# A change to a kernel

A Trainium2 kernel in raw Bass. Each change is traced through the code before it is run; then its result is given, and at the end why.

## The inputs

From the reference program:

~~~python
D_MODEL = 1024
BATCH = 1
SEQ = 512
DEPTH = 2
HEAD_DIM = 64
NSA_Q_HEADS = 6
NSA_KV_HEADS = 2
NSA_HPG = NSA_Q_HEADS // NSA_KV_HEADS
NSA_WIDTH = NSA_Q_HEADS * HEAD_DIM
N_BRANCH = 3
NSA_KV_COLS = N_BRANCH * 2 * NSA_KV_HEADS * HEAD_DIM
CMP_BLOCK = 32
CMP_STRIDE = 16
CMP_HIDDEN = 64
SEL_BLOCK = 64
SEL_TOP_N = 16
WINDOW = 512
FORCE_SCORE = 1.0e4
GLA_HEADS = 6
GLA_DK = 32
GLA_DV = 64
GLA_WIDTH = GLA_HEADS * GLA_DV
GLA_GATE_RANK = 16
GLA_GATE_NORM = 16.0
GLA_CHUNK = 64
POOL_WINDOWS = (2, 4, 8, 16)
POOL_GROUPS = 4
POOL_GROUP = 64
POOL_WIDTH = POOL_GROUPS * POOL_GROUP
MIX_WIDTH = NSA_WIDTH + GLA_WIDTH + POOL_WIDTH
SPLIT_SIZES = (NSA_WIDTH, NSA_KV_COLS, NSA_Q_HEADS * N_BRANCH,
               GLA_HEADS * GLA_DK, GLA_HEADS * GLA_DK, GLA_WIDTH, GLA_GATE_RANK, GLA_WIDTH,
               POOL_WIDTH)
P_IN = sum(SPLIT_SIZES)
D_FF = 4 * D_MODEL
ROPE_THETA = 500000.0
ROPE_DIM = HEAD_DIM // 4
Q_BLOCK = 128
SEL_Q_BLOCK = 32
LN_EPS = 1e-5
NA_QC = 16
def setup_inputs(seed=0):
    out = dict(first_inputs(seed))
    for name, value in second_inputs(seed + 1).items():
        if name != "x":
            out[name + "_2"] = value
    return out
def setup_inputs(seed=0):
    import zlib
    import numpy as np
    out = dict(_drawn_inputs(seed))
    spreads = {}
    factors = {'cmp_pos': 8.815,
     'gla_w_gate2': 2.931,
     'gla_b_gate': 8.0,
     'gla_norm_g': 22.282,
     'pool_scale': 25.904,
     'b_sink_2': 8.0}
    for name, (base, spread) in spreads.items():
        noise = np.random.default_rng([zlib.crc32(name.encode()), seed]).standard_normal(out[name].shape)
        drawn = base * np.exp(spread * noise) if base else spread * noise
        out[name] = __import__('jax').numpy.asarray(drawn.astype(out[name].dtype))
    for name, factor in factors.items():
        out[name] = (out[name] * factor).astype(out[name].dtype)
    return out
~~~

## The kernel

This version passes the check below. Parts that the changes do not touch are left out, as marked.

~~~python
from contextlib import ExitStack, contextmanager
import numpy as np
import concourse.bass as bass
from concourse import mybir
F32 = mybir.dt.float32
F32R = mybir.dt.float32r
ALU = mybir.AluOpType
ACT = mybir.ActivationFunctionType
AX = mybir.AxisListType
P = 128
S = 512
D = 1024
DC = D // P
QT = S // P
UNIT = 1024
DEPTH = 2
ALPHA = (2 * DEPTH) ** 0.25
# ... lines 18 to 24 left out
N_PROJ = 21
# ... lines 26 to 28 left out
V_LN = 0
V_RMS = 64
# ... lines 31 to 58 left out
    122: [("read_out", 1)], 123: [("read", 2)], 125: [("silu", 2)], 127: [("read_copy", 2)], 129: [("read_sq", 2)],
    132: [("read_norm", 2)], 135: [("read_out", 2)], 138: [("pools", 0)], 144: [("scores", 0)],
    147: [("values_in", 0)], 149: [("exps", (0, i)) for i in range(5)], 150: [("scores", 1)], 153: [("norm", 0)],
    155: [("values_in", 1)]}
# ... lines 63 to 70 stand in the diff
    return (0, 1, 4, 5, 7)[i] if i < 5 else (i + 1) % 2
def banks_embed(i):
    return (5, 0, 1, 4, 6, 5, 0, 1)[i]
EMB_BANKS = ((6, 7, 5, 0), (1, 4, 6, 7))
def together(width, lag=None):
# ... lines 76 to 78 left out
            order += [(t, k) for t in range(width)]
        if lag is not None and k >= lag:
            order.append((width, k - lag))
# ... lines 82 to 91 stand in the diff
    at, due = 0, []
    n = yield
    while True:
        out_ = []
        for _ in range(n):
            if at < n_tiles * 8 + 8 * part:
# ... lines 98 to 101 left out
                if at <= n_tiles * 8:
                    m, kc = order[at - 1] if at <= len(order) else divmod(at - 1, 8)
                    if kc == 7:
                        out_.append(("unit", m))
                        if turned(m):
                            due.append((m, at + (12 if at <= len(order) else 3)))
                else:
                    b = at - n_tiles * 8
                    if b % 8 == 0:
                        out_.append(("unit", n_tiles + b // 8 - 1))
# ... lines 112 to 117 left out
    at = moved = 0
# ... lines 119 to 125 left out
        for _ in range(n):
# ... lines 127 to 222 left out
class Count:
    def __init__(self, eng):
        self.eng, self.n, self.loops, self.homes = eng, {}, [], []
    def start(self, route):
        self.route, self.i = route, 0
        self.homes = []
    def peek(self):
        return self.route(self.i)
    def at(self, name, back=0, div=1, mult=1):
        v = (self.n.get(name, 0) // div - back) * mult
        for i, per in self.loops:
            k = per.get(name, 0) // div * mult
            if k:
                v = i * k + v
        return v
    def tick(self, name, k=1):
        self.n[name] = self.n.get(name, 0) + k
    def next_tile(self):
        self.b = b = self.peek()
        self.i += 1
        self.tick("tile")
        self.tick(f"used{b}")
        self.homes.append((b, self.n[f"used{b}"]))
        return b
    def skip_tiles(self, n):
        for _ in range(n):
            self.next_tile()
    def wait(self, sem, k=1):
        self.tick(sem.name, k)
        self.eng.wait_ge(sem, self.at(sem.name))
    @contextmanager
    def loop(self, rounds, **per):
        if rounds == 1:
            yield 0
            return
        start = dict(self.n)
        with self.eng.Fori(0, rounds) as i:
            self.loops.append((i, per))
            yield i
            self.loops.pop()
        did = {k: v - start.get(k, 0) for k, v in self.n.items() if v != start.get(k, 0)}
        assert did == per, f"one round adds {did}"
        for k, v in per.items():
            self.n[k] += v * (rounds - 1)
def build(nc, stream, x_t, p_t, small, vecs, tab1, tab_a, tab_b, consts, out):
    n_units = stream.shape[0]
    with ExitStack() as ctx:
        place = [16512]
        def at(name, shape, dt=F32, offset=None):
            size = int(np.prod(shape[1:])) * 4
            if offset is None:
                offset = place[0]
                place[0] += (size + 31) // 32 * 32
            return nc.alloc_sbuf_tensor_at(name, shape, dt, offset=offset)
        def sem(name):
            s = ctx.enter_context(nc.semaphore(name))
            return s
# ... lines 280 to 289 left out
        sq = [at(f"sq{i}", [P, S]) for i in range(2)]
        tmp = [at(f"tmp{i}", [P, S]) for i in range(2)]
        prod = [at(f"prod{i}", [P, S]) for i in range(2)]
        acc = at("acc", [P, S])
        rs = at("rs", [P, S])
        rs_in = at("rs_in", [P, S])
        ident = at("ident", [P, P])
        ones = at("ones", [P, P])
        vec = at("vec", [P, V_N])
        mix_at = place[0]
        mid = at("mid", [P, FF2C, 2, S], F32R)
# ... lines 301 to 361 left out
        bank = [ctx.enter_context(nc.psum_tensor(f"bank{i}", [P, S], F32)) for i in range(8)]
        raw_in = [sem(f"raw_in{i}") for i in range(4)]
        apart_in = sem("apart_in")
        hi_done = sem("hi_done")
        split_done = sem("split_done")
        unit_done = sem("unit_done")
        bank_free = [sem(f"bank_free{i}") for i in range(8)]
        relu_done = sem("relu_done")
        mid_hi, mid_ready = sem("mid_hi"), sem("mid_ready")
        sq_done, acc_done = sem("sq_done"), sem("acc_done")
# ... lines 372 to 377 stand in the diff
        part_made, h_ready = sem("part_made"), sem("h_ready")
        consts_in = sem("consts_in")
        h_in = [sem(f"h_in{i}") for i in range(4)]
# ... lines 381 to 440 left out
        def _(sp):
            c = Count(sp)
            for n in range(n_units):
# ... lines 444 to 448 left out
                if n >= 4:
                    held = max(u for u in range(n) if u not in APART and in_ring(u) == in_ring(n) - 4)
                    sp.wait_ge(unit_done, held + 1)
# ... lines 452 to 457 left out
        def _(pool):
            c = Count(pool)
            pool.dma_start(ident[:, :], consts[0]).then_inc(consts_in, 16)
            pool.dma_start(ones[:, :], consts[1]).then_inc(consts_in, 16)
# ... lines 462 to 465 left out
            def acc_read():
                k = c.n.get("stats", 0)
                if k:
                    pool.wait_ge(stat_done, k)
                c.tick("stats")
            def square_sums():
                acc_read()
                c.wait(pre_done)
                pool.memset(acc[:, :], 0.0).then_inc(acc_done, 1)
                c.wait(acc_done)
                for m in range(DC - 1):
                    c.wait(sq_done)
                    pool.tensor_tensor(acc[:, :], acc[:, :], sq[m % 2][:, :], ALU.add).then_inc(acc_done, 1)
                    c.wait(acc_done)
                c.tick("sq_done")
            def z_sums():
                acc_read()
                for m in range(DC - 1):
                    b = c.next_tile()
                    if m == 0:
                        pool.wait_ge(bank_free[b], c.at(f"used{b}"))
                    if m:
                        pool.wait_ge(bank_free[b], c.at(f"used{b}"))
                        pool.tensor_tensor(acc[:, :], h[:, 0, :] if m == 1 else acc[:, :], h[:, m, :],
# ... lines 490 to 495 stand in the diff
            def window_sums(k):
                a, b = acc[:, :], rs_in[:, :]
                src = proj[:, PU + k, :]
                cur, nxt, w, res = src, a, 1, {}
                for _ in range(2 + 2 * k):
                    pool.tensor_copy(nxt[:, 0:w], cur[:, 0:w])
                    link(pool.tensor_tensor(nxt[:, w:S], cur[:, w:S], cur[:, 0:S - w], ALU.add))
# ... lines 503 to 505 left out
                for e in range(2):
                    r = slice(e * HD, e * HD + HD)
                    ins = pool.tensor_tensor(win[r, :], res[(2, 4, 8, 16)[2 * k + e]][r, :],
                                             tb1[r, T_ICNT + k * S:T_ICNT + k * S + S], ALU.mult)
                link(ins)
                pool.tensor_tensor(src, win[:, :], src, ALU.subtract).then_inc(pooled, 1)
                c.wait(pooled)
            def first_mixers(order):
                c.start(banks_first)
                for stage, k in plan_n(order):
                    if stage == "unit" and k < N_PROJ:
                        b = c.next_tile()
                        if k in ROPED:
                            pool.wait_ge(bank_free[b], c.at(f"used{b}"))
# ... lines 520 to 523 left out
                            pool.tensor_tensor(ap, ap, rt, ALU.add).then_inc(rope_done, 1)
                        elif PU <= ORDER[k] < PU + 2:
                            pool.wait_ge(bank_free[b], c.at(f"used{b}"))
                            window_sums(ORDER[k] - PU)
                    elif stage == "part":
                        c.next_tile()
            def after(units_):
                pool.wait_ge(unit_done, units_)
            ffn, ple = 2 * FF2C + 3 * DC, 2 + DC
            u = 0
            for layer in range(DEPTH):
                if layer:
                    after(u)
                else:
                    pool.wait_ge(raw_in[1], 16)
                pool.dma_start(sm[:, SM_G2:], small[layer, :, SM_G2:]).then_inc(g2_in, 16)
                pool.dma_start(sm[:, 0:SM_G2], small[layer, :, 0:SM_G2]).then_inc(sm_in, 16)
                pool.dma_start(tb1[:, :], tab1).then_inc(tab_in, 16)
# ... lines 542 to 550 stand in the diff
                pool.wait_ge(bank_free[c.b], c.at(f"used{c.b}"))
                link(pool.tensor_tensor(rt, rt, sin, ALU.mult))
                pool.tensor_tensor(ap, ap, rt, ALU.add).then_inc(rotated, 1)
                c.tick("rope")
            def ropes_a():
                c.start(banks_mixer)
                for stage, k in plan_a():
                    if stage == "unit" and k < A_NEED:
                        c.next_tile()
                        if k % A_TILES < A_QK:
                            rope(aq[k // A_TILES % 2][:, k % A_TILES, :], tba[:, A_SIN:A_SIN + S])
                    elif stage == "part":
                        c.next_tile()
            def ropes_b():
                c.start(banks_mixer)
                for stage, k in plan_b():
                    if stage == "unit" and k < len(B_TILES):
                        c.next_tile()
# ... lines 569 to 572 left out
            for layer in range(DEPTH):
# ... lines 574 to 589 left out
                pool.wait_ge(sq_used, DC * (2 * DEPTH + 4 * layer + 3))
# ... lines 591 to 600 left out
        def _(pe):
# ... lines 602 to 607 left out
            def free_tile():
                b = c.next_tile()
                if c.n[f"used{b}"] > 1:
                    pe.wait_ge(bank_free[b], c.at(f"used{b}", back=1))
                return bank[b][:, :]
            def unit(dst, src, chunks, start, stop, ready=None):
                pe.wait_ge(split_done, c.at("unit") + 1)
                for j, kc in enumerate(chunks):
                    if ready is not None:
                        c.wait(ready)
                    mm = piece(dst, c.n.get("unit", 0), kc % 8 * P, src, kc, start and j == 0,
                               stop and j == len(chunks) - 1)
                mm.then_inc(unit_done, 1)
                c.tick("unit")
# ... lines 622 to 625 left out
            def tiles_of(n, src, spread=(range(8),), ready=None):
                for k in range(4):
                    tile(src, spread, *((ready,) if k == 0 else ()))
                with c.loop(n // 4 - 1, unit=4 * len(spread), **TILES4):
                    for k in range(4):
                        tile(src, spread)
            def first_tiles(order, summed=True, before=None):
                u, dst = c.n["unit"], {}
                for t, kc in order:
                    if t == 0:
                        if kc == 7 and summed:
                            pre_sum()
                        c.wait(x_ready)
                    if kc == 0:
                        if before is not None:
                            before(t)
                        dst[t] = free_tile()
                        pe.wait_ge(split_done, u + t + 1)
                    mm = piece(dst[t], u + t, kc * P, x, kc, kc == 0, kc == 7)
                    if kc == 7:
                        mm.then_inc(unit_done, 1)
                        c.tick("unit")
            def read_all():
                pe.wait_ge(bank_free[c.b], c.at(f"used{c.b}"))
                if c.n.get("pairs", 0):
                    pe.wait_ge(ot_ready, c.n["pairs"])
            def stat(added, n, last, made=None):
                c.wait(added, n)
                pe.matmul(bank[2][:, :], ones[:, :], acc[:, :], start=True, stop=False)
                if made is None:
                    read_all()
                else:
                    c.wait(made, DC)
                pe.matmul(bank[2][:, :], ones[:, :], last, start=False, stop=True).then_inc(stat_done, 1)
            def stat_z():
                stat(z_added, DC - 2, h[:, DC - 1, :])
            def stat_sq():
                stat(acc_done, DC, sq[1][:, :], sq_done)
            def stat_chunks():
                for k in range(DC):
                    c.wait(sq_made)
# ... lines 667 to 672 stand in the diff
                pe.matmul(bank[3][:, :], ones[:, :], acc[:, :], start=True, stop=True).then_inc(pre_done, 1)
            def turn(groups, banks=(4, 5)):
                for g in groups:
# ... lines 676 to 678 left out
                    for i, (dst, src) in enumerate(g):
# ... lines 680 to 682 left out
            def ds():
                for n in range(8):
                    t, half = n // 2, n % 2
                    r = slice(half * 64, half * 64 + 64)
                    for hh in range(6):
                        gi, q = hh // 4, hh % 4
                        mm = pe.matmul(bank[(2, 3, 6, 7)[half * 2 + gi]][q * 32:q * 32 + 32, n // 2 * HD:n // 2 * HD + HD],
# ... lines 690 to 713 left out
            def evicted(k):
                b, used = c.homes[k]
                if c.n[f"used{b}"] == used:
                    pe.wait_ge(bank_free[b], used)
# ... lines 718 to 813 left out
            def dense_n(layer, n, order):
# ... lines 815 to 832 left out
                if m < N_PROJ and j == 7 or m >= N_PROJ and n % 8 == 7:
                    mm.then_inc(unit_done, 1)
# ... lines 835 to 839 left out
            def rest_n(layer):
                for m in range(DC):
                    dst = free_tile()
                    for j in range(DC - N_PART):
                        kc, at_ = MIXED[N_PART + j], m * (DC - N_PART) + j
                        if at_ % 8 == 0:
                            pe.wait_ge(split_done, c.at("unit") + 1)
# ... lines 847 to 849 left out
                        if at_ % 8 == 7:
                            mm.then_inc(unit_done, 1)
# ... lines 852 to 855 left out
            for layer in range(DEPTH):
# ... lines 857 to 859 left out
                for stage, k in plan_n(order):
# ... lines 861 to 885 left out
                    elif stage == "read_norm":
# ... lines 887 to 889 left out
                        pe.matmul(bank[6][:, :], tb1[:, T_B64:T_B64 + P], sq[0][:, :], start=True, stop=True).then_inc(go_stat, 1)
# ... lines 891 to 902 left out
                    elif stage == "values":
                        values(layer, k)
                c.tick("pairs", 3)
# ... lines 906 to 925 stand in the diff
                for k in range(4):
                    tile(x)
                with c.loop(FF2C // 2 - 2, unit=4, **TILES4):
                    for k in range(4):
                        tile(x)
                tiles_of(8, mid, (range(0, 8), range(8, 16), range(16, FF2C)), ready=mid_ready)
            def dense(n, n_tiles, part, o, outs0):
                m, kc = BY_THREE[n] if n < len(BY_THREE) else divmod(n, 8)
# ... lines 934 to 939 left out
                if kc == 0:
                    free_tile()
# ... lines 942 to 950 left out
                if own and kc == 7 or not own and n % 8 == 7:
                    mm.then_inc(unit_done, 1)
# ... lines 953 to 955 left out
            def rest(part, n_chunks, o, outs0):
                for m in range(DC):
                    dst = free_tile()
                    for kc in range(part, n_chunks):
                        at_ = m * (n_chunks - part) + kc - part
                        if at_ % 8 == 0:
                            pe.wait_ge(split_done, c.at("unit") + 1)
# ... lines 963 to 965 left out
                    if at_ % 8 == 7:
                        mm.then_inc(unit_done, 1)
# ... lines 968 to 1078 left out
            for layer in range(DEPTH):
# ... lines 1080 to 1088 left out
                for n in range(2):
                    pe.wait_ge(split_done, c.n["unit"] + 1)
                    for j, b in enumerate(EMB_BANKS[n]):
                        pe.wait_ge(bank_free[b], c.n[f"used{b}"])
# ... lines 1093 to 1098 left out
                        else:
                            mm.then_inc(unit_done, 1)
# ... lines 1101 to 1104 left out
                first_tiles(GATED, before=lambda t: pe.wait_ge(emb_read, 8 * layer + 3 + t))
# ... lines 1106 to 1110 left out
        def _(act):
            c = Count(act)
            def split(k=1):
                for _ in range(k):
                    n = c.n.get("split", 0)
                    if n < n_units:
                        if n in APART:
                            c.wait(apart_in, 16)
                        else:
                            act.wait_ge(raw_in[in_ring(n) % 4], c.at("ring", back=-1, div=4, mult=16))
                            c.tick("ring")
                        act.activation(wh[n % 4][:, :], raw_of(n)[:, :], ACT.Copy).then_inc(hi_done, 1)
                        c.tick("split")
            def split_after(d, counts):
                split(counts[d] if d < len(counts) else 1)
# ... lines 1126 to 1128 left out
            def rstd(src, e, dst=rs):
                link(act.activation(dst[:, :], src, ACT.Ln, bias=eps[:, e:e + 1]))
                act.activation(dst[:, :], dst[:, :], ACT.Exp, scale=-0.5).then_inc(rstd_ready, 1)
            def square(k):
                n = c.n.get("sqm", 0)
                if n >= 2:
# ... lines 1135 to 1147 stand in the diff
                    if to_x:
                        act.activation(x[:, k, 0, :], prod[k % 2][:, :], ACT.Identity, bias=bias)
                        c.tick("affine")
# ... lines 1151 to 1156 stand in the diff
                square(k)
                if k == 1:
                    split()
            def unit_over():
                if c.n.get("begun", 0):
                    c.n["begun"] -= 1
# ... lines 1163 to 1171 stand in the diff
            def rms_pre(g, then=None):
                for k in range(DC):
                    pre_chunk(g, k, h_ready)
# ... lines 1175 to 1177 left out
            def rms_post():
                c.wait(stat_done)
                rstd(bank[2][:, :], 1)
            def tile_square(n):
                for k in range(n):
                    c.wait(unit_done)
                    if k < n - 1:
                        split()
                square_of(bank[c.next_tile()][:, :])
                split()
            def square_of(src):
                k = c.n.get("sqs", 0)
                act.wait_ge(acc_done, c.at("acc") + 1)
                act.activation(sq[k % 2][:, :], src, ACT.Square).then_inc(sq_done, 1)
# ... lines 1192 to 1207 left out
            for layer in range(DEPTH):
# ... lines 1209 to 1249 left out
                for stage, k in plan_n(BY_TWO if layer else []):
                    if stage == "unit":
                        c.wait(unit_done)
# ... lines 1253 to 1274 left out
                    elif stage == "read_sq":
                        c.wait(go_copied)
                        act.activation(sq[0][:, :], tmp[0][:, :], ACT.Square).then_inc(go_sq, 1)
# ... lines 1278 to 1301 left out
                        act.wait_ge(o_done, 12 * layer + 4 * k + 4)
                        act.activation(x[:, k, 0, :], bank[7][:, :], ACT.Copy).then_inc(ot_hi, 1)
                for k in range(DC - N_PART):
# ... lines 1305 to 1330 stand in the diff
                def two(i, counts=()):
                    for k in range(2):
                        unit_over()
                        b = c.next_tile()
                        split_after(2 * k, counts)
                        act.wait_ge(bank_free[b], c.at(f"used{b}"))
                        act.activation(tmp[k][:, :], tmp[k][:, :], ACT.Silu).then_inc(gate_made, 1)
                        c.wait(unit_done)
                        c.next_tile()
                        split_after(2 * k + 1, counts)
                        c.wait(pair_made)
                        act.activation(mid[:, i * 2 + k, 0, :], prod[k][:, :], ACT.Copy).then_inc(mid_hi, 1)
                c.start(banks_gated)
                two(0, AFTER_NORM)
                two(1)
                with c.loop(FF2C // 2 - 2, split=4, ring=4, unit_done=4, pair_made=2, **TILES4) as i:
# ... lines 1347 to 1356 left out
            def rest(n_units):
                for m in range(DC):
                    b = c.next_tile()
                    ended = (m + 1) * n_units % 8 == 0
                    if ended:
                        c.wait(unit_done)
                    act.wait_ge(bank_free[b], c.at(f"used{b}"))
# ... lines 1364 to 1436 left out
            for layer in range(DEPTH):
# ... lines 1438 to 1450 left out
                def emb_out(n, j):
                    if j < 3:
                        act.wait_ge(emb_made, 6 * layer + 3 * n + j + 1)
                    else:
                        c.wait(unit_done)
# ... lines 1456 to 1466 left out
                for k in range(DC):
# ... lines 1468 to 1470 left out
                    act.wait_ge(bank_free[b], c.at(f"used{b}"))
                    act.activation(tmp[k % 2][:, :], tmp[k % 2][:, :], ACT.Sigmoid).then_inc(gate_made, 1)
# ... lines 1473 to 1477 left out
                if layer < DEPTH - 1:
                    rms_pre(g + 64)
        @block.vector
        def _(dve):
            c = Count(dve)
            def split(k=1):
                for _ in range(k):
                    n = c.n.get("hi_done", 0)
                    if n < n_units:
                        c.wait(hi_done)
                        dve.tensor_tensor(low_of(n)[:, :], raw_of(n)[:, :], wh[n % 4][:, :].bitcast(F32),
                                          ALU.subtract).then_inc(split_done, 1)
            def split_after(d, counts):
                split(counts[d] if d < len(counts) else 1)
            def link(ins):
                ins.then_inc(dve_step, 1)
                c.wait(dve_step)
            def free(ins):
                ins.then_inc(bank_free[c.next_tile()], 1)
# ... lines 1497 to 1511 stand in the diff
                                             ALU.mult, ALU.mult).then_inc(normed, 1)
                scaled(0)
                scaled(1)
                for k in range(DC):
                    if k + 2 < DC:
# ... lines 1517 to 1526 stand in the diff
                                         x[:, k, 0, :].bitcast(F32), ALU.mult, ALU.subtract).then_inc(x_ready, 1)
                if k:
                    both = 2 if k == 1 else 1
                    c.wait(sq_made, both)
                    dve.tensor_tensor(acc[:, :], sq[0][:, :] if k == 1 else acc[:, :], sq[k % 2][:, :],
                                      ALU.add).then_inc(sq_used, both)
                    c.wait(sq_used, both)
                if k == 1:
                    split()
            def residual(g, pre=None, then=None):
                c.wait(rstd_ready)
                def part(k):
                    dve.scalar_tensor_tensor(prod[k % 2][:, :], y[:, k, :], vec[:, g + k:g + k + 1], rs[:, :],
                                             ALU.mult, ALU.mult).then_inc(part_made, 1)
                def add(k):
                    c.wait(part_made)
                    dve.tensor_tensor(h[:, k, :], h[:, k, :], prod[k % 2][:, :], ALU.add).then_inc(h_ready, 1)
                part(0)
                add(0)
# ... lines 1546 to 1557 left out
            def unit_over():
                if c.n.get("begun", 0):
                    c.n["begun"] -= 1
                else:
                    c.wait(unit_done)
            def begin():
                c.wait(unit_done)
                split()
                c.tick("begun")
                c.wait(rstd_ready)
# ... lines 1568 to 1570 left out
            def copy_tile_sq(dst, n):
                for k in range(n):
                    c.wait(unit_done)
# ... lines 1574 to 1583 left out
            def gate_sum(layer, i):
# ... lines 1585 to 1591 left out
                dve.tensor_tensor_scan(gt[0][0:w, i, :], tb1[0:w, T_RESET:T_RESET + S], tmp[i][0:w, :], 0.0,
                                       ALU.mult, ALU.add).then_inc(gk_done, 1)
            def settled():
                dve.wait_ge(bank_free[c.b], c.at(f"used{c.b}"))
            def decay(i):
# ... lines 1597 to 1605 left out
                dve.tensor_tensor(b3, last, b3, ALU.subtract).then_inc(gk_done, 1)
            def end(i):
                w, kc = ((128, GK), (64, GKX))[i]
                c.wait(gla_exp)
                ins = dve.tensor_tensor(proj[0:w, kc, :], proj[0:w, kc, :], gt[0][0:w, i, :], ALU.mult)
# ... lines 1611 to 1614 left out
            def states():
                link(dve.memset(st_gla[:, 0, :, :], 0.0))
                c.wait(ds_done)
                for n in range(7):
                    for gi, w in enumerate((128, 64)):
                        ins = dve.scalar_tensor_tensor(
# ... lines 1621 to 1625 left out
            def inside(t):
                c.wait(am_done)
                for hh in range(6):
                    ins = dve.scalar_tensor_tensor(
# ... lines 1630 to 1674 left out
            def read_copy():
                c.wait(go_done)
                dve.tensor_copy(tmp[0][0:64, :], bank[2][0:64, :])
                dve.tensor_copy(tmp[0][64:128, :], bank[3][64:128, :]).then_inc(go_copied, 1)
            def read_out(layer, cc):
# ... lines 1680 to 1684 left out
                dve.tensor_tensor(proj[:, GO + cc, :], tmp[1][:, :], prod[0][:, :], ALU.mult).then_inc(go_out, 1)
                c.wait(go_out)
            def scores(layer, s):
# ... lines 1688 to 1693 left out
                for b in range(2):
                    for g in range(2):
                        dve.tensor_tensor_reduce(
                            out=sc1[s % 2][:, g, b, 0:n], in0=bank[2 + 2 * b + g][:, 0:n], in1=caus, scale=1.0,
                            scalar=-3.0e38, op0=ALU.add, op1=ALU.max, accum_out=mx1[:, s % 3, g, b:b + 1]).then_inc(score_read, 1)
                        c.wait(score_read)
                dve.tensor_scalar(nm1[:, s % 3, :, :], mx1[:, s % 3, :, :], -0.125, None, ALU.mult).then_inc(max_ready, 1)
                if t == 0:
                    for g in range(2):
                        dve.tensor_tensor(scc[:, g, :], bank[4 + g][:, P:2 * P], tb1[:, T_CMP:T_CMP + P],
                                          ALU.add).then_inc(score_read, 1)
# ... lines 1705 to 1709 left out
                    dve.tensor_tensor(four, four, top, ALU.subtract).then_inc(cmax_ready, 1)
# ... lines 1711 to 1750 left out
            for layer in range(DEPTH):
                c.start(banks_first)
                for stage, k in plan_n(BY_TWO if layer else []):
                    if stage == "unit":
                        c.wait(unit_done)
# ... lines 1756 to 1809 left out
                    elif stage == "out_lo":
                        c.wait(ot_hi)
                        dve.tensor_tensor(x[:, k, 1, :], bank[7][:, :], x[:, k, 0, :].bitcast(F32),
                                          ALU.subtract).then_inc(ot_ready, 1)
                for m in range(DC):
                    blocks_ = range(m * (DC - N_PART), (m + 1) * (DC - N_PART))
                    ended = any(at_ % 8 == 7 for at_ in blocks_)
                    if ended:
                        c.wait(unit_done)
                    if blocks_[-1] % 8 != 7:
                        c.wait(part_done)
                    b = bank[c.peek()]
# ... lines 1822 to 1852 stand in the diff
                        scale_tile(tmp[k][:, :])
                        split_after(2 * k, counts)
                        scale_tile(prod[k][:, :])
                        split_after(2 * k + 1, counts)
                        dve.wait_ge(bank_free[c.b], c.at(f"used{c.b}"))
                        c.wait(gate_made)
                        dve.tensor_tensor(prod[k][:, :], tmp[k][:, :], prod[k][:, :], ALU.mult).then_inc(pair_made, 1)
                        c.wait(mid_hi)
                        lo_of(mid[:, i * 2 + k, 1, :], prod[k][:, :], mid[:, i * 2 + k, 0, :], mid_ready)
                c.start(banks_gated)
                two(0, AFTER_NORM)
                two(1)
                with c.loop(FF2C // 2 - 2, hi_done=4, unit_done=4, mid_hi=2, gate_made=2, **{"made mid_ready": 2}, **TILES4) as i:
# ... lines 1866 to 1870 left out
                with c.loop(2, hi_done=12, unit_done=12, sq_done=4, **TILES4) as i:
# ... lines 1872 to 1889 left out
            def rest(n_units):
                for m in range(DC):
                    if (m + 1) * n_units % 8:
                        c.wait(part_done)
                    else:
                        c.wait(unit_done)
# ... lines 1896 to 1899 left out
            def out_low(dst, src, hi, n):
                dve.wait_ge(o_hi, n + 1)
                dve.tensor_tensor(dst, src, hi.bitcast(F32), ALU.subtract).then_inc(o_lo, 1)
# ... lines 1903 to 2008 left out
            for layer in range(DEPTH):
# ... lines 2010 to 2020 left out
                def emb_splits(k):
                    if k in (2, 4):
                        c.wait(unit_done)
# ... lines 2024 to 2027 left out
                for k in range(DC):
# ... lines 2029 to 2032 left out
                    dve.tensor_tensor(y[:, k, :], tmp[k % 2][:, :], emb[:, k, :], ALU.mult).then_inc(sig_done, 1)
# ... lines 2034 to 2099 left out
        for half in range(2):
# ... lines 2101 to 2182 left out
~~~

## The check

Each version is built for the chip and then run in the instruction-level simulator with its race detector on. The run must end, and the outputs must be finite and agree with the reference within bounds. A version can fail by a data race, a semaphore race, a deadlock, NaN or inf, wrong values, a read of memory that it has not written, or a refusal by the build. The simulator fills memory that was never written with NaN and refuses most reads of bytes that still belong to an earlier tile.

## Change 1, to the kernel above

~~~diff
--- before.py
+++ after.py
@@ -63,8 +63,6 @@
 TILES4 = dict(tile=4, used0=1, used1=1, used4=1, used5=1)
 def banks_first(i):
     return (0, 1, 4)[i] if i < 3 else (i + 1) % 2
-def banks_up(i):
-    return (0, 1, 4, 5)[i % 4]
 def banks_gated(i):
     return (0, 1, 4, 5, 6, 0, 1, 4)[i] if i < 8 else (5, 0, 1, 4)[i % 4]
 def banks_mixer(i):
@@ -82,10 +80,10 @@
     return order
 BY_TWO, BY_THREE, GATED = together(2), together(3, 2), together(3, 4)
 AFTER_NORM, AFTER_EMBED = (0, 1, 0), (1, 1, 0, 1, 0)
-SECTIONS = [N_PROJ + DC + 8 * DC] * DEPTH
+SECTIONS = [N_PROJ + DC, 8 * DC] * DEPTH
 for mixer_units in (40, 20):
     SECTIONS += [2 * FF2C + 3 * DC, mixer_units, 2 * FF2C + 3 * DC, 2 + DC]
-APART = [sum(SECTIONS[:i]) + (6 if SECTIONS[i] == 2 + DC else 4) for i in range(DEPTH, len(SECTIONS))]
+APART = [sum(SECTIONS[:i]) + (6 if n == 2 + DC else 4) for i, n in enumerate(SECTIONS) if n != N_PROJ + DC]
 def in_ring(n):
     return n - sum(u < n for u in APART)
 def woven(n_tiles, part, turned, order):
@@ -372,6 +370,8 @@
         z_added = sem("z_added")
         gate_made, pair_made = sem("gate_made"), sem("pair_made")
         stat_done, pre_done = sem("stat_done"), sem("pre_done")
+        shift_made, shifted, moved_sq, spread_done, spread_made = (
+            sem("shift_made"), sem("shifted"), sem("moved_sq"), sem("spread_done"), sem("spread_made"))
         centred, sq_made, sq_used = sem("centred"), sem("sq_made"), sem("sq_used")
         rstd_ready, normed, affine = sem("rstd_ready"), sem("normed"), sem("affine")
         x_hi, x_ready = sem("x_hi"), sem("x_ready")
@@ -490,6 +490,30 @@
                                            ALU.add).then_inc(z_added, 1)
                         c.wait(z_added)
                 c.next_tile()
+            def moved_sums():
+                acc_read()
+                def add(m, first):
+                    pool.tensor_tensor(acc[:, :], h[:, 0, :] if first else acc[:, :], h[:, m, :], ALU.add).then_inc(z_added, 1)
+                    c.wait(z_added)
+                homes = [c.next_tile() for _ in range(DC)]
+                used = [u for _, u in c.homes[-DC:]]
+                for m in range(4):
+                    pool.wait_ge(bank_free[homes[m]], used[m])
+                    if m:
+                        add(m, m == 1)
+                c.wait(shift_made)
+                c.wait(shifted, DC)
+                for m in range(DC - 1):
+                    if m >= 5:
+                        pool.wait_ge(bank_free[homes[m]], used[m])
+                    c.wait(sq_made)
+                    if m:
+                        add(m, m == 1)
+                        pool.tensor_tensor(rs_in[:, :], sq[0][:, :] if m == 1 else rs_in[:, :], sq[m % 2][:, :],
+                                           ALU.add).then_inc(sq_used, 2 if m == 1 else 1)
+                        c.wait(sq_used, 2 if m == 1 else 1)
+                c.tick("sq_made")
+                c.tick("sq_used")
             def link(ins):
                 ins.then_inc(pool_step, 1)
                 c.wait(pool_step)
@@ -542,9 +566,11 @@
                 u += N_PROJ + DC + 8 * DC
                 first_mixers(BY_TWO if layer else [])
                 z_sums()
-                c.start(banks_up)
+                c.tick("sq_made", DC)
+                c.tick("sq_used", DC)
+                c.start(banks_gated)
                 c.skip_tiles(16 + DC + 16)
-                z_sums()
+                moved_sums()
             def rope(ap, sin):
                 k = c.n.get("rope", 0)
                 rt = prod[k % 2][:, :]
@@ -667,6 +693,25 @@
                     pe.matmul(bank[3][:, :], ones[:, :], sq[k % 2][:, :], start=k == 0,
                               stop=k == DC - 1).then_inc(sq_used, 1)
                 c.tick("sq_used", DC)
+            def last_tiles():
+                for m in range(DC):
+                    dst = free_tile()
+                    unit(dst, mid, range(0, 8), True, False, ready=mid_ready if m == 0 else None)
+                    if m == DC - 1:
+                        c.wait(shifted, DC)
+                        c.wait(z_added, DC - 2)
+                        pe.matmul(bank[2][:, :], ones[:, :], acc[:, :], start=True, stop=False)
+                        c.wait(sq_used, DC - 1)
+                        pe.matmul(bank[3][:, :], ones[:, :], rs_in[:, :], start=True, stop=False)
+                    unit(dst, mid, range(8, 16), False, True, ready=mid_ready if m == 0 else None)
+                    if m == 4:
+                        c.wait(z_added, 3)
+                        pe.matmul(bank[2][:, :], ones[:, :], acc[:, :], start=True, stop=True).then_inc(shift_made, 1)
+                read_all()
+                pe.matmul(bank[2][:, :], ones[:, :], h[:, DC - 1, :], start=False, stop=True).then_inc(stat_done, 1)
+                c.wait(sq_made, DC)
+                pe.matmul(bank[3][:, :], ones[:, :], sq[1][:, :], start=False, stop=True).then_inc(spread_done, 1)
+                c.tick("sq_used")
             def pre_sum():
                 c.tick("sq_made", DC)
                 c.wait(sq_used, DC)
@@ -906,20 +951,19 @@
                 rest_n(layer)
                 stat_z()
                 stat_chunks()
-                c.start(banks_up)
+                c.start(banks_gated)
                 for half in range(2):
                     if half == 0:
-                        first_tiles(BY_TWO, summed=False)
-                        for k in range(2):
+                        first_tiles(BY_THREE, summed=False)
+                        for k in range(4):
                             tile(x)
-                        with c.loop(3, unit=4, **TILES4):
+                        with c.loop(2, unit=4, **TILES4):
                             for k in range(4):
                                 tile(x)
+                        tiles_of(8, mid, (range(0, 8), range(8, 16)), ready=mid_ready)
                     else:
                         tiles_of(16, x)
-                    tiles_of(8, mid, (range(0, 8), range(8, 16)), ready=mid_ready)
-                stat_z()
-                stat_chunks()
+                        last_tiles()
             def ffn2():
                 c.start(banks_gated)
                 first_tiles(BY_THREE)
@@ -1135,13 +1179,21 @@
                     act.wait_ge(sq_used, n - 1)
                 act.activation(sq[k % 2][:, :], h[:, k, :], ACT.Square).then_inc(sq_made, 1)
                 c.tick("sqm")
-            def layer_norm(g, b, to_x, after=None):
+            def spread():
                 c.tick("stat_done")
                 for k in range(DC):
                     c.wait(centred)
                     square(k)
                 c.wait(sq_used, DC)
                 rstd(bank[3][:, :], 0)
+            def moved_spread():
+                c.wait(stat_done)
+                act.activation(tmp[0][:, :], bank[2][:, :], ACT.Square).then_inc(moved_sq, 1)
+                c.wait(spread_made)
+                rstd(rs[:, :], 0)
+                c.tick("sq_used", DC)
+                c.tick("centred", DC)
+            def layer_norm(g, b, to_x, after=None, wide=False):
                 for k in range(DC):
                     c.wait(normed)
                     bias = vec[:, b + k:b + k + 1]
@@ -1151,6 +1203,14 @@
                     act.activation(h[:, k, :], prod[k % 2][:, :], ACT.Identity, bias=bias).then_inc(affine, 1)
                     if after is not None:
                         after(k)
+                    if wide and k == 1:
+                        split()
+                if wide:
+                    begin()
+            def begin():
+                c.wait(unit_done)
+                split()
+                c.tick("begun")
             def pre_chunk(g, k, ready):
                 c.wait(ready)
                 act.activation(x[:, k, 0, :], h[:, k, :], ACT.Copy, scale=vec[:, g + k:g + k + 1]).then_inc(x_hi, 1)
@@ -1163,9 +1223,7 @@
                 else:
                     c.wait(unit_done)
             def pre_rstd():
-                c.wait(unit_done)
-                split()
-                c.tick("begun")
+                begin()
                 c.tick("sq_used", DC)
                 c.wait(pre_done)
                 rstd(bank[3][:, :], 1, rs_in)
@@ -1305,26 +1363,45 @@
                     c.wait(unit_done)
                     split()
                 c.skip_tiles(DC)
-                layer_norm(V_LN + 32 * layer, V_LN + 32 * layer + 8, True)
-                def up4(i):
+                spread()
+                layer_norm(V_LN + 32 * layer, V_LN + 32 * layer + 8, True, wide=True)
+                def up4(i, counts=()):
                     for k in range(4):
-                        c.wait(unit_done)
+                        unit_over()
                         b = c.next_tile()
                         act.activation(tmp[k % 2][:, :], bank[b][:, :], ACT.Relu).then_inc(relu_done, 1)
-                        split()
+                        split_after(k, counts)
                         act.wait_ge(bank_free[b], c.at(f"used{b}"))
                         act.activation(mid[:, i * 4 + k, 0, :], prod[k % 2][:, :], ACT.Copy).then_inc(mid_hi, 1)
-                c.start(banks_up)
-                for half in range(2):
-                    up4(0)
-                    with c.loop(3, split=4, ring=4, unit_done=4, **TILES4) as i:
-                        up4(i + 1)
-                    with c.loop(2, split=8, ring=8, unit_done=8, **TILES4):
-                        for k in range(4):
-                            for _ in range(2):
-                                c.wait(unit_done)
-                                split()
-                            c.next_tile()
+                c.start(banks_gated)
+                up4(0, AFTER_NORM)
+                up4(1)
+                with c.loop(2, split=4, ring=4, unit_done=4, **TILES4) as i:
+                    up4(i + 2)
+                with c.loop(2, split=8, ring=8, unit_done=8, **TILES4):
+                    for k in range(4):
+                        for _ in range(2):
+                            c.wait(unit_done)
+                            split()
+                        c.next_tile()
+                up4(0)
+                with c.loop(3, split=4, ring=4, unit_done=4, **TILES4) as i:
+                    up4(i + 1)
+                for m in range(DC):
+                    c.wait(unit_done)
+                    split()
+                    c.wait(unit_done)
+                    b = c.next_tile()
+                    if m >= 5:
+                        act.wait_ge(bank_free[b], c.at(f"used{b}"))
+                        square(m)
+                    split()
+                    if m == 4:
+                        for k in range(5):
+                            c.wait(shifted)
+                            square(k)
+                        c.tick("shifted", DC - 5)
+                moved_spread()
                 layer_norm(V_LN + 32 * layer + 16, V_LN + 32 * layer + 24, layer == 0,
                            None if layer == 0 else lambda k: pre_chunk(V_RMS, k, affine))
             def ffn2(embed=False):
@@ -1497,15 +1574,27 @@
             def lo_of(dst, src, hi, done):
                 dve.tensor_tensor(dst, src, hi.bitcast(F32), ALU.subtract).then_inc(done, 1)
                 c.tick(f"made {done.name}")
-            def layer_norm(g, to_x, after=None):
+            def layer_norm(g, to_x, after=None, wide=False, moved=False):
+                def centre(k):
+                    dve.tensor_tensor(h[:, k, :], h[:, k, :], bank[2][:, :], ALU.subtract).then_inc(centred, 1)
                 c.wait(stat_done)
-                for k in range(DC):
-                    dve.tensor_tensor(h[:, k, :], h[:, k, :], bank[2][:, :], ALU.subtract).then_inc(centred, 1)
-                c.wait(centred, DC)
+                if moved:
+                    c.wait(moved_sq)
+                for k in range(1 if moved else DC):
+                    centre(k)
+                if moved:
+                    c.wait(spread_done)
+                    dve.tensor_tensor(rs[:, :], bank[3][:, :], tmp[0][:, :], ALU.subtract).then_inc(spread_made, 1)
+                    for k in range(1, 4):
+                        centre(k)
+                else:
+                    c.wait(centred, DC)
                 c.tick("sq_made", DC)
                 c.tick("sq_used", DC)
                 c.wait(rstd_ready)
                 def scaled(k):
+                    if moved:
+                        c.wait(centred)
                     if k >= 2:
                         c.wait(affine)
                     dve.scalar_tensor_tensor(prod[k % 2][:, :], h[:, k, :], vec[:, g + k:g + k + 1], rs[:, :],
@@ -1517,10 +1606,18 @@
                         scaled(k + 2)
                     else:
                         c.wait(affine)
+                    if moved and k + 4 < DC:
+                        centre(k + 4)
                     if to_x:
                         lo_of(x[:, k, 1, :], h[:, k, :], x[:, k, 0, :], x_ready)
                     elif after is not None:
                         after(k)
+                    if wide and k == 1:
+                        split()
+                if wide:
+                    c.wait(unit_done)
+                    split()
+                    c.tick("begun")
             def low_part(g, k):
                 c.wait(x_hi)
                 dve.scalar_tensor_tensor(x[:, k, 1, :], h[:, k, :], vec[:, g + k:g + k + 1],
@@ -1822,31 +1919,49 @@
                     free(dve.tensor_tensor(h[:, m, :], h[:, m, :], b[:, :], ALU.add))
                     if ended:
                         split()
-                layer_norm(V_LN + 32 * layer, True)
-                def up4(i):
+                layer_norm(V_LN + 32 * layer, True, wide=True)
+                def up4(i, counts=()):
                     for k in range(4):
-                        c.wait(unit_done)
+                        unit_over()
                         c.wait(relu_done)
                         b = bank[c.peek()]
                         free(dve.tensor_tensor(prod[k % 2][:, :], tmp[k % 2][:, :], b[:, :], ALU.mult))
-                        split()
+                        split_after(k, counts)
                         c.wait(mid_hi)
                         lo_of(mid[:, i * 4 + k, 1, :], prod[k % 2][:, :], mid[:, i * 4 + k, 0, :], mid_ready)
-                c.start(banks_up)
-                for half in range(2):
-                    up4(0)
-                    with c.loop(3, hi_done=4, unit_done=4, relu_done=4, mid_hi=4, **{"made mid_ready": 4}, **TILES4) as i:
-                        up4(i + 1)
-                    with c.loop(2, hi_done=8, unit_done=8, **TILES4) as i:
-                        for k in range(4):
-                            c.wait(unit_done)
-                            split()
-                            c.wait(unit_done)
-                            b = bank[c.peek()]
-                            hm = h[:, i * 4 + k, :]
-                            free(dve.scalar_tensor_tensor(hm, hm, ALPHA if half == 0 else 1.0, b[:, :], ALU.mult, ALU.add))
-                            split()
-                layer_norm(V_LN + 32 * layer + 16, layer == 0, lambda k: low_part(V_RMS, k))
+                c.start(banks_gated)
+                UP = dict(hi_done=4, unit_done=4, relu_done=4, mid_hi=4, **{"made mid_ready": 4}, **TILES4)
+                up4(0, AFTER_NORM)
+                up4(1)
+                with c.loop(2, **UP) as i:
+                    up4(i + 2)
+                with c.loop(2, hi_done=8, unit_done=8, **TILES4) as i:
+                    for k in range(4):
+                        c.wait(unit_done)
+                        split()
+                        c.wait(unit_done)
+                        b = bank[c.peek()]
+                        hm = h[:, i * 4 + k, :]
+                        free(dve.scalar_tensor_tensor(hm, hm, ALPHA, b[:, :], ALU.mult, ALU.add))
+                        split()
+                up4(0)
+                with c.loop(3, **UP) as i:
+                    up4(i + 1)
+                for m in range(DC):
+                    c.wait(unit_done)
+                    split()
+                    c.wait(unit_done)
+                    b = bank[c.peek()]
+                    free(dve.tensor_tensor(h[:, m, :], h[:, m, :], b[:, :], ALU.add))
+                    split()
+                    if m == 4:
+                        c.wait(shift_made)
+                        settled()
+                        for k in range(DC):
+                            dve.scalar_tensor_tensor(h[:, k, :], bank[2][:, :], -2.0, h[:, k, :],
+                                                     ALU.mult, ALU.add).then_inc(shifted, 1)
+                        c.wait(shifted, DC)
+                layer_norm(V_LN + 32 * layer + 16, layer == 0, lambda k: low_part(V_RMS, k), moved=True)
             def ffn2(embed=False):
                 def two(i, counts=()):
                     for k in range(2):
~~~

### Trace

1. The hunks, in order.
 - `banks_up` goes. `SECTIONS` is split into 29 and 64 units per layer, and `APART` gains an entry at offset 4 of each 64-unit section.
 - New semaphores: `shift_made`, `shifted`, `moved_sq`, `spread_done`, `spread_made`.
 - Pool: `moved_sums` replaces the second `z_sums`. It touches `acc`, `rs_in`, `sq`, `z_added` and `sq_used`. The route becomes `banks_gated`.
 - PE: `last_tiles` (banks 2 and 3) replaces the second half's `tiles_of(8, mid, ...)`, `stat_z` and `stat_chunks`. The first half uses `BY_THREE`.
 - ACT: `spread`/`moved_spread`, `wide`, `begin`, and a new ffn1 schedule that squares inside the down loop.
 - DVE: `layer_norm` gains `wide` and `moved`. `up4` is rescheduled, and a shift of all eight `h` chunks comes at m = 4.

2. Routes and loops. `banks_gated` gives 0,1,4,5,6,0,1,4 and then repeats (5,0,1,4). PE runs `BY_THREE`, which is `together(3, 2)` (three tiles plus one lagging), then four tiles, then two rounds of four, which makes 16. ACT and DVE run `up4(0)`, `up4(1)` and two rounds, also 16. The down part takes 8 tiles, the second up half 4 + 12, and the last part 8. Pool skips 16 + 8 + 16 = 40 and then takes 8. Every looped group of four starts at i ≥ 8 and covers banks 5,0,1,4 once each, as `TILES4` declares. Closed.

3. Sections. 29 + 64 = 93 units, and Pool's `u += N_PROJ + DC + 8 * DC` is 21 + 8 + 64 = 93. The counts agree. The contents of `together` and the exact lead of `split` into each section are partly left out; nothing printed places an APART unit inside a counted loop.

4. The shift. Is every chunk settled when DVE rewrites it?
 - Pool waits for `bank_free` of tiles 0..3 and makes three `z_added` increments (m = 1, 2, 3).
 - PE does `c.wait(z_added, 3)` after tile 4, writes bank 2 and increments `shift_made`.
 - DVE waits for `shift_made`, and `settled()` waits for tile 4's own increment, which covers `h[:, 4]`.
 - Chunks 5..7 get the shift before their last additive term, which commutes with it.
 - Pool cannot overwrite `acc` before `c.wait(shift_made)`, so the matmul's read of `acc` is over. PE restarts bank 2 only after `c.wait(shifted, DC)`, so DVE's reads of it are over. Closed.

5. Arithmetic and legality. `ones` holds data from `consts`, unseen. The -2.0 applied to a half sum gives the mean of the first four chunks if `ones` is 1/D. Any common shift leaves the normalised result unchanged, since the spread is bank 3 minus the square of bank 2. The shift has one PSUM tensor input, and so does `rs = bank[3] - tmp[0]`; the PSUM page of the Trainium skill allows one such input to a VectorE instruction. Pool's new operands (`h`, `acc`, `sq`, `rs_in`) are all in SBUF.

6. Could ACT and DVE meet in bank 2 at the norm? ACT reads it in `act.activation(tmp[0][:, :], bank[2][:, :], ACT.Square).then_inc(moved_sq, 1)`, and DVE does `c.wait(moved_sq)` before `centre(0)`. Bank 3 is read by DVE only after `spread_done`. No collision.

7. Layer 0 square buffers.
 - After the first norm `sq_used` is 8, from `stat_chunks`, and `sqm` is 8.
 - ACT's moved squares wait for n − 1: k = 0 waits for 7, k = 1 for 8, k = 2 for 9, k = 7 (n = 15) for 14.
 - Pool adds 2 at m = 1 (to 10), then 11, 12, 13, 14, and 15 at m = 6.
 - k = 2 is released at 10. k = 4 waits for 11, given at m = 2. k = 7 waits for 14, given at m = 5. No stall.
 - For m ≥ 5 `square(m)` follows `bank_free`, which DVE gives after its shift.

8. Does `moved_sums` leave `sq_used` at the count every engine assumes? The increments are `.then_inc(sq_used, 2 if m == 1 else 1)` under `if m:` in `for m in range(DC - 1)`. That is m = 1..6, or 2 + 5 = 7. The eighth chunk is read by PE in `pe.matmul(bank[3][:, :], ones[:, :], sq[1][:, :], start=False, stop=True).then_inc(spread_done, 1)`, which increments `spread_done` and not `sq_used`. The counters move by 8 all the same: Pool waits for 7 and does `c.tick("sq_used")`; PE waits for `DC - 1` and does `c.tick("sq_used")`; ACT does `c.tick("sq_used", DC)`; DVE does the same. `tick` only edits the Python counter, as `self.n[name] = self.n.get(name, 0) + k` shows. After layer 0 the semaphore is 8 + 7 = 15 and the counters say 16.

9. Could something else supply the missing one? The replaced `stat_chunks` gave eight increments, one per matmul. DVE's chunk sums under `if k:` give 2 + 6 = 8 but stand in a different helper, used with the residual norms. The unchanged wait `pool.wait_ge(sq_used, DC * (2 * DEPTH + 4 * layer + 3))` budgets DC × 2·DEPTH = 32 for this first part. That is exactly two norms of eight in each of two layers, with no spare increment from left-out lines. The old code met that figure with four `stat_chunks` of 8. The new total is at most 8 + 7 + 8 + 7 = 30.

10. Layer 1, first norm. The semaphore starts at 15 and `sqm` at 16.
 - k = 0: ACT waits for 15, which is met.
 - k = 1: it waits for 16, met by PE's increment for chunk 0.
 - k = 2: it waits for 17, met by chunk 1.
 - k = 7 (n = 23): it waits for 22, met by chunk 6, since 15 + 7 = 22.
 - PE's chunk 7 brings the semaphore to 23.
 - `spread()` then runs `c.wait(sq_used, DC)`. ACT's counter is 8 (layer 0 `spread`) + 8 (tick in `moved_spread`) + 8 = 24, so it waits for 24 while the semaphore stands at 23.

11. Can a later increment free it? The next ones are Pool's in layer 1's `moved_sums`. They need `sq_made` from ACT squares, and those come after this wait in ACT's program. PE has no later `sq_used` increment, and its next tiles cannot run either. Those need `x_ready`, which DVE gives only after `rstd_ready` from ACT's `rstd` behind the blocked wait. DVE is stopped at `c.wait(rstd_ready)`. The cycle is closed.

12. Remaining places. `rs_in` is read by PE before `spread_done`, and ACT goes on only after `spread_made`, so its later reuse is ordered. The `z_added` counts agree at 9 per `moved_sums` (3 + 6, against PE waits of 3 and `DC - 2` = 6). `sq_made` agrees at 8. `shifted` agrees at 8 on all four engines (ACT 5 + 3). The `acc_read` calls remain two per layer.

13. Weighing. Nothing in layer 0's printed accesses shows a race. The one certain fault is the short `sq_used` count, met in layer 1's first layer norm on every schedule: a wait for 24 against a final 23. The forecast is a hang there, before any output is written.

Verdict before the run: it deadlocks (chance of passing: 4 in 100).

### Result

The version deadlocked.

~~~text
DeadlockException: Deadlock detected!
simulate(): machine quiescent with 29 timeline(s) still parked — deadlock:
  core 0 I-1438: parked on SemWait { wait: SyncWait { sync_type: semaphore, id: 113, ant_name: Some("bank_free5"), wait_mode: sem_ge_imm, wait_value: Some(21), wait_reg: None }, receive_overhead_ns: 8 }
  core 0 I-16323: parked on SemWait { wait: SyncWait { sync_type: semaphore, id: 133, ant_name: Some("sq_used"), wait_mode: sem_ge_imm, wait_value: Some(24), wait_reg: None }, receive_overhead_ns: 8 }
  core 0 I-20617: parked on SemWait { wait: SyncWait { sync_type: semaphore, id: 134, ant_name: Some("rstd_ready"), wait_mode: sem_ge_imm, wait_value: Some(9), wait_reg: None }, receive_overhead_ns: 7 }
[cut]
~~~

## Trying a fix

Steps 8 to 11 already found it: `moved_sums` and `last_tiles` give `sq_used` seven increments where every engine counts eight. ACT is parked on 24 against 23, and DVE on `rstd_ready` 9 behind it; the printed list is cut.

~~~diff
--- before.py
+++ after.py
@@ -703,5 +703,5 @@
                         pe.matmul(bank[2][:, :], ones[:, :], acc[:, :], start=True, stop=False)
                         c.wait(sq_used, DC - 1)
-                        pe.matmul(bank[3][:, :], ones[:, :], rs_in[:, :], start=True, stop=False)
+                        pe.matmul(bank[3][:, :], ones[:, :], rs_in[:, :], start=True, stop=False).then_inc(sq_used, 1)
                     unit(dst, mid, range(8, 16), False, True, ready=mid_ready if m == 0 else None)
                     if m == 4:
~~~

The matmul runs once per `last_tiles`, after the wait for Pool's seven, so the totals become 16 and 32 as counted, and no wait for 15 or less can race it. The new count does not cover PE's last read of `sq[1]`, but ACT first waits for `spread_made`, which follows `spread_done`. No space is added. The main risk is a second fault in layer 1 or in the left-out schedule, which the hang hid. Chance of passing: 77 in 100.

The patched version passed the check.

The run confirms that the added increment frees layer 1's first norm and that nothing else fails in this check; the patched version was not run on a chip. It cures the fault and gives up none of the change. "every engine" is too wide: Pool, PE, ACT and DVE count `sq_used`, and no printed SP line does. The eighth count now means that `rs_in` was read; `sq[1]` rests on `spread_made`, so a later wait on the count alone would not cover it.

## Why change 1 failed

The rule comes from the code: `tick` edits only a Python count, while `wait_ge` needs real increments. Before the change, the `stat_chunks` matmul that read the eighth square also made the eighth increment. The line on `bank_free5` is likely Pool at the first `bank_free` wait of `moved_sums`, since tile 40 of `banks_gated` is bank 5. A chip would hang too (not run): the Trainium skill's page on debugging hangs names unsatisfiable semaphore waits as a cause.

The trace in hindsight. The forecast before the first run was right. Steps 8, 10 and 11 decided it, and their conclusions hold.

Step 9 has a false phrase and a false total. The phrase says that the `if k:` sums are "used with the residual norms". They stand in `low_part`, which this `layer_norm` also receives through `lambda k: low_part(V_RMS, k)` and runs in layer 1. Those 8 increments come after the blocked wait, so the result is unaffected. The total of at most 30 leaves them out: a finished first part would make 30 + 8 = 38, against 40 in the old code, so 32 is not its whole budget. Step 9's reading of 32 as four norms of 8, with nothing to spare, is an inference over left-out lines.

Step 3 rests on left-out lines. The patched version keeps the sections and the shift, so its pass bears out steps 3 to 7 for the simulator only.

To carry over. When a change drops an increment of a counted semaphore or moves it onto another one, add up the real `then_inc` amounts on the old one and compare them with every engine's `tick` and `wait`, carrying the total into the next layer.
